# Start-up of the first projection: the first column tile of x, the norm_g load and the PE warm-up count are rearranged over the queues and engines

A Trainium2 kernel in raw Bass, reviewed for correctness before it was run.

## The reference

~~~python
import math
import jax, jax.numpy as jnp
from jax import lax
import numpy as np
D_MODEL = 1024
BATCH = 1
SEQ = 1024
DEPTH = 1
N_MIXERS = 3
CHUNK = 64
Q_BLOCK = 128
RMS_EPS = 1e-6
LN_EPS = 1e-5
CONV_WIDTH = D_MODEL
CONV_K = 31
FOX_HEAD_DIM = 64
FOX_HEADS = D_MODEL // FOX_HEAD_DIM
FOX_WIDTH = FOX_HEADS * FOX_HEAD_DIM
SSM_WIDTH = D_MODEL
SSM_GROUP = 16
SSM_GROUPS = SSM_WIDTH // SSM_GROUP
SSM_STATE = 64
DT_MIN = 1e-3
DT_MAX = 1e-1
N_CONV_LAYERS = len(range(0, DEPTH, N_MIXERS))
N_FOX_LAYERS = len(range(1, DEPTH, N_MIXERS))
N_SSM_LAYERS = len(range(2, DEPTH, N_MIXERS))
kernel_name = "interleaved_conv_fox_s5_trunk"
def rms_norm(x, g):
    xf = x.astype(jnp.float32)
    y = xf * lax.rsqrt(jnp.mean(xf * xf, axis=-1, keepdims=True) + RMS_EPS)
    return (y * g.astype(jnp.float32)).astype(x.dtype)
def head_rms(x, g):
    xf = x.astype(jnp.float32)
    return xf * lax.rsqrt(jnp.mean(xf * xf, axis=-1, keepdims=True) + RMS_EPS) * g.astype(jnp.float32)
def conv_mixer(h, w_in, conv_w, conv_b, ln_g, ln_b, w_out):
    z = h @ w_in
    a, b, gate = jnp.split(z, 3, axis=-1)
    u = a * jax.nn.sigmoid(b)
    u = lax.conv_general_dilated(
        u, conv_w[:, None, :], window_strides=(1,), padding=[(CONV_K - 1, 0)],
        dimension_numbers=("NWC", "WIO", "NWC"), feature_group_count=CONV_WIDTH,
    ) + conv_b
    uf = u.astype(jnp.float32)
    mu = jnp.mean(uf, axis=-1, keepdims=True)
    var = jnp.mean(jnp.square(uf - mu), axis=-1, keepdims=True)
    uf = (uf - mu) * lax.rsqrt(var + LN_EPS) * ln_g.astype(jnp.float32) + ln_b.astype(jnp.float32)
    u = jax.nn.silu(uf).astype(h.dtype) * jax.nn.silu(gate)
    return u @ w_out
def fox_mixer(h, w_in, f_bias, q_g, k_g, w_out):
    bsz, seq, _ = h.shape
    z = h @ w_in
    q, k, v, gate, f_logit = jnp.split(
        z, [FOX_WIDTH, 2 * FOX_WIDTH, 3 * FOX_WIDTH, 4 * FOX_WIDTH], axis=-1)
    shp = (bsz, seq, FOX_HEADS, FOX_HEAD_DIM)
    q = head_rms(q.reshape(shp), q_g)
    k = head_rms(k.reshape(shp), k_g)
    v = v.reshape(shp).astype(jnp.float32)
    log_f = jax.nn.log_sigmoid(f_logit.astype(jnp.float32) + f_bias.astype(jnp.float32))
    cum = jnp.cumsum(log_f, axis=1).transpose(0, 2, 1)
    scale = 1.0 / math.sqrt(FOX_HEAD_DIM)
    outs = []
    for blk in range(seq // Q_BLOCK):
        q0 = blk * Q_BLOCK
        q1 = q0 + Q_BLOCK
        s = jnp.einsum("bqhd,bkhd->bhqk", q[:, q0:q1], k[:, :q1]) * scale
        decay = cum[:, :, q0:q1, None] - cum[:, :, None, :q1]
        causal = jnp.arange(q0, q1)[:, None] >= jnp.arange(q1)[None, :]
        s = jnp.where(causal, s + decay, -jnp.inf)
        p = jax.nn.softmax(s, axis=-1)
        outs.append(jnp.einsum("bhqk,bkhd->bqhd", p, v[:, :q1]))
    o = jnp.concatenate(outs, axis=1).reshape(bsz, seq, FOX_WIDTH).astype(h.dtype)
    o = o * jax.nn.silu(gate)
    return o @ w_out
def _complex_affine_combine(e1, e2):
    a1r, a1i, b1r, b1i = e1
    a2r, a2i, b2r, b2i = e2
    ar = a2r * a1r - a2i * a1i
    ai = a2r * a1i + a2i * a1r
    br = a2r * b1r - a2i * b1i + b2r
    bi = a2r * b1i + a2i * b1r + b2i
    return (ar, ai, br, bi)
def ssm_mixer(h, w_in, log_dt, a_re, a_im, b_re, b_im, c_re, c_im, d_skip, w_glu, b_glu, w_out):
    bsz, seq, _ = h.shape
    f32 = jnp.float32
    z = h @ w_in
    u, gate = jnp.split(z, 2, axis=-1)
    uf = u.astype(f32)
    a_re = a_re.astype(f32)
    a_im = a_im.astype(f32)
    dt = jnp.exp(log_dt.astype(f32))[:, None]
    mag = jnp.exp(a_re * dt)
    ang = a_im * dt
    abar_re = mag * jnp.cos(ang)
    abar_im = mag * jnp.sin(ang)
    den = a_re * a_re + a_im * a_im
    nr = abar_re - 1.0
    ni = abar_im
    zr = ((nr * a_re + ni * a_im) / den)[..., None]
    zi = ((ni * a_re - nr * a_im) / den)[..., None]
    b_re = b_re.astype(f32)
    b_im = b_im.astype(f32)
    bb_re = zr * b_re - zi * b_im
    bb_im = zr * b_im + zi * b_re
    ug = uf.reshape(bsz, seq, SSM_GROUPS, SSM_GROUP)
    bu_re = jnp.einsum("bsgc,gpc->sbgp", ug, bb_re)
    bu_im = jnp.einsum("bsgc,gpc->sbgp", ug, bb_im)
    ar_t = jnp.broadcast_to(abar_re, (seq, 1, SSM_GROUPS, SSM_STATE))
    ai_t = jnp.broadcast_to(abar_im, (seq, 1, SSM_GROUPS, SSM_STATE))
    _, _, xr, xi = lax.associative_scan(
        _complex_affine_combine, (ar_t, ai_t, bu_re, bu_im), axis=0)
    y = (jnp.einsum("sbgp,gcp->bsgc", xr, c_re.astype(f32))
         - jnp.einsum("sbgp,gcp->bsgc", xi, c_im.astype(f32)))
    y = y.reshape(bsz, seq, SSM_WIDTH) + d_skip.astype(f32) * uf
    g = jax.nn.gelu(y)
    y = g * jax.nn.sigmoid(g @ w_glu.astype(f32) + b_glu.astype(f32))
    y = y.astype(h.dtype) * jax.nn.silu(gate)
    return y @ w_out
def setup_inputs(seed: int = 0) -> dict:
    key = jax.random.key(seed)
    ks = jax.random.split(key, 32)
    nrm = jax.random.normal
    D = D_MODEL
    x = nrm(ks[0], (BATCH, SEQ, D), jnp.float32)
    norm_g = 1.0 + 0.02 * nrm(ks[1], (DEPTH, D), jnp.float32)
    a_w_in = nrm(ks[2], (N_CONV_LAYERS, D, 3 * CONV_WIDTH), jnp.float32) * D ** -0.5
    a_conv_w = nrm(ks[3], (N_CONV_LAYERS, CONV_K, CONV_WIDTH), jnp.float32) * CONV_K ** -0.5
    a_conv_b = 0.02 * nrm(ks[4], (N_CONV_LAYERS, CONV_WIDTH), jnp.float32)
    a_ln_g = 1.0 + 0.02 * nrm(ks[5], (N_CONV_LAYERS, CONV_WIDTH), jnp.float32)
    a_ln_b = 0.02 * nrm(ks[6], (N_CONV_LAYERS, CONV_WIDTH), jnp.float32)
    a_w_out = nrm(ks[7], (N_CONV_LAYERS, CONV_WIDTH, D), jnp.float32) * CONV_WIDTH ** -0.5
    b_w_in = nrm(ks[8], (N_FOX_LAYERS, D, 4 * FOX_WIDTH + FOX_HEADS), jnp.float32) * D ** -0.5
    b_f_bias = jax.random.uniform(ks[9], (N_FOX_LAYERS, FOX_HEADS), jnp.float32, 1.0, 5.0)
    b_q_norm = 1.0 + 0.02 * nrm(ks[10], (N_FOX_LAYERS, FOX_HEAD_DIM), jnp.float32)
    b_k_norm = 1.0 + 0.02 * nrm(ks[11], (N_FOX_LAYERS, FOX_HEAD_DIM), jnp.float32)
    b_w_out = nrm(ks[12], (N_FOX_LAYERS, FOX_WIDTH, D), jnp.float32) * FOX_WIDTH ** -0.5
    G, P, Cg = SSM_GROUPS, SSM_STATE, SSM_GROUP
    c_w_in = nrm(ks[13], (N_SSM_LAYERS, D, 2 * SSM_WIDTH), jnp.float32) * D ** -0.5
    c_log_dt = jax.random.uniform(ks[14], (N_SSM_LAYERS, G), jnp.float32,
                                  math.log(DT_MIN), math.log(DT_MAX))
    c_a_re = -0.5 + 0.01 * nrm(ks[15], (N_SSM_LAYERS, G, P), jnp.float32)
    c_a_im = (jnp.pi * jnp.arange(P, dtype=jnp.float32))[None, None, :] \
        + 0.01 * nrm(ks[16], (N_SSM_LAYERS, G, P), jnp.float32)
    c_b_re = nrm(ks[17], (N_SSM_LAYERS, G, P, Cg), jnp.float32) * (2 * Cg) ** -0.5
    c_b_im = nrm(ks[18], (N_SSM_LAYERS, G, P, Cg), jnp.float32) * (2 * Cg) ** -0.5
    c_c_re = nrm(ks[19], (N_SSM_LAYERS, G, Cg, P), jnp.float32) * 0.5
    c_c_im = nrm(ks[20], (N_SSM_LAYERS, G, Cg, P), jnp.float32) * 0.5
    c_d = nrm(ks[21], (N_SSM_LAYERS, SSM_WIDTH), jnp.float32)
    c_w_glu = nrm(ks[22], (N_SSM_LAYERS, SSM_WIDTH, SSM_WIDTH), jnp.float32) * SSM_WIDTH ** -0.5
    c_b_glu = 0.02 * nrm(ks[23], (N_SSM_LAYERS, SSM_WIDTH), jnp.float32)
    c_w_out = nrm(ks[24], (N_SSM_LAYERS, SSM_WIDTH, D), jnp.float32) * SSM_WIDTH ** -0.5
    return {
        "x": x, "norm_g": norm_g,
        "a_w_in": a_w_in, "a_conv_w": a_conv_w, "a_conv_b": a_conv_b,
        "a_ln_g": a_ln_g, "a_ln_b": a_ln_b, "a_w_out": a_w_out,
        "b_w_in": b_w_in, "b_f_bias": b_f_bias, "b_q_norm": b_q_norm,
        "b_k_norm": b_k_norm, "b_w_out": b_w_out,
        "c_w_in": c_w_in, "c_log_dt": c_log_dt, "c_a_re": c_a_re, "c_a_im": c_a_im,
        "c_b_re": c_b_re, "c_b_im": c_b_im, "c_c_re": c_c_re, "c_c_im": c_c_im,
        "c_d": c_d, "c_w_glu": c_w_glu, "c_b_glu": c_b_glu, "c_w_out": c_w_out,
    }
def reference(x, norm_g,
              a_w_in, a_conv_w, a_conv_b, a_ln_g, a_ln_b, a_w_out,
              b_w_in, b_f_bias, b_q_norm, b_k_norm, b_w_out,
              c_w_in, c_log_dt, c_a_re, c_a_im, c_b_re, c_b_im, c_c_re, c_c_im,
              c_d, c_w_glu, c_b_glu, c_w_out):
    h = x
    for layer in range(DEPTH):
        kind = layer % N_MIXERS
        j = layer // N_MIXERS
        hn = rms_norm(h, norm_g[layer])
        if kind == 0:
            y = conv_mixer(hn, a_w_in[j], a_conv_w[j], a_conv_b[j], a_ln_g[j], a_ln_b[j], a_w_out[j])
        elif kind == 1:
            y = fox_mixer(hn, b_w_in[j], b_f_bias[j], b_q_norm[j], b_k_norm[j], b_w_out[j])
        else:
            y = ssm_mixer(hn, c_w_in[j], c_log_dt[j], c_a_re[j], c_a_im[j], c_b_re[j], c_b_im[j],
                          c_c_re[j], c_c_im[j], c_d[j], c_w_glu[j], c_b_glu[j], c_w_out[j])
        h = h + y
    return h
_drawn_inputs = setup_inputs
def setup_inputs(seed=0):
    import zlib
    import numpy as np
    out = dict(_drawn_inputs(seed))
    spreads = {}
    factors = {'norm_g': 5.148, 'a_conv_b': 4.271, 'a_ln_g': 6.773, 'a_ln_b': 7.998}
    for name, (base, spread) in spreads.items():
        noise = np.random.default_rng([zlib.crc32(name.encode()), seed]).standard_normal(out[name].shape)
        drawn = base * np.exp(spread * noise) if base else spread * noise
        out[name] = __import__('jax').numpy.asarray(drawn.astype(out[name].dtype))
    for name, factor in factors.items():
        out[name] = (out[name] * factor).astype(out[name].dtype)
    return out
~~~

## The kernel before

This version passed the check below.

Parts that the change does not touch are left out, as marked.

~~~python
from contextlib import ExitStack
import concourse.bass as bass
from concourse import mybir
F32 = mybir.dt.float32
F32R = mybir.dt.float32r
ALU = mybir.AluOpType
ACT = mybir.ActivationFunctionType
P = 128
HALF = 512
RMS_EPS = 1e-6
LN_EPS = 1e-5
STAGES = [("ab", 0), ("ab", 1), ("ab", 2), ("ab", 3), ("ab", 4), ("ab", 5), ("ab", 6), ("ab", 7),
          ("g", 0), ("g", 1), ("g", 2), ("g", 3), ("g", 4), ("g", 5), ("g", 6), ("g", 7)]
POOL_TILES = (1, 4)
VECTOR_TILES = (0, 2, 3, 5, 6, 7)
CHAINS = ("odd", "before", "sum")
ROUNDS = [(chain, k) for k in range(1, 16) for chain in CHAINS if (chain, k) != ("before", 15)]
SUM_LAG = 2
LAGGED = [(chain, k - SUM_LAG * (chain == "sum")) for k in range(1, 16 + SUM_LAG) for chain in CHAINS
          if 0 < k - SUM_LAG * (chain == "sum") < 15 + (chain != "before")]
LAGGED.insert(LAGGED.index(("odd", 15)) + 2, ("y_odd", 0))
SHARED_TILE = 7
SHARED = [step for step in LAGGED if step[0] not in ("before", "y_odd")] + [("less", 0), ("y_odd", 0), ("y_even", 0)]
CONV_TRANSPOSES = {(9, 1): [(2, 0), (2, 1)],
# ... lines 25 to 29 left out
MID_TRANSPOSES = {(6, 1): [("conv", 0, 0), ("conv", 0, 1)],
                  (21, 1): [("conv", 7, 0), ("conv", 7, 1)]}
STATS_AT = {10: [0], 14: [1], 19: [2]}
MEAN_SPREAD_AT = {(22, 0, 3): 0, (22, 0, 7): 1}
RSTD_SPREAD_AT = {(22, 0, 7): 0, (22, 1, 2): 1}
POOL_SCALES = {0: (1, 3, 5, 7), 1: (1, 3)}
STEPS_BY = {2: (0, 0, 0), 3: (0, 0, 12), 4: (12, 12, 29), 5: (29, 35, 41),
# ... lines 37 to 41 left out
FIRSTS_BY = {2: (0, 3), 3: (0, 3), 4: (3, 3), 5: (3, 3),
# ... lines 43 to 47 left out
FIRST_AFTER = (0, 0, 0, 14, 14, 16, 35, 36, 38, 52, 53, 55, 74, 75, 77, 93, 94)
PRODUCTS_BY = {2: (0, 0), 3: (0, 0), 4: (0, 7), 5: (10, 14),
# ... lines 50 to 54 left out
W_LO_AT = {5: 0, 6: 0, 7: 4, 8: 11, 9: 17, 10: 24, 11: 30, 12: 38, 13: 44, 14: 47,
           15: 53, 16: 61, 17: 67, 18: 74, 19: 81, 20: 88, 21: 95, 22: 103, 23: 108}
BOTH_AT = ((0, 5), (0, 6), (11, 9), (24, 11), (38, 12), (47, 15), (61, 17), (74, 19))
HALF_ORDER = {0: (1, 0), 1: (1, 0), 4: (1, 0), 5: (1, 0)}
RAW_ORDER = ((0, 1), (0, 0), (1, 0))
ROW_ORDER = (4, 5, 6, 7, 0, 1, 2, 3)
ROWS_BEFORE = {2: (4,), 3: (5,), 4: (6,), 5: (7,)}
DIAGS_BEFORE = {5: (4, 5, 6), 6: (7,)}
SPREAD_AT = {1: (0, 4), 0: (3, 0, 3)}
CK = 4
V_SOURCE = ((0, 0), (4, 0), (0, 0), (4, 1), (4, 1), (0, 1), (4, 0))
V_SLOT = ((0, 0), (4, 0), (0, 1), (4, 1), (0, 0), (4, 0), (0, 1))
V_SUM = {2: 0, 5: 1, 4: 2, 6: 3}
W_OPS = [("lo", 0, 0), ("lo", 0, 1), ("lo", 1, 0), ("lo", 1, 1),
# ... lines 69 to 71 left out
W_OP = {op: n + 1 for n, op in enumerate(W_OPS)}
W_BY_VECTOR = {("+11", 4, 0): 1, ("+11", 4, 1): 2, ("lo", 3, 0): 3, ("lo", 3, 1): 4}
W_IN_A = (1, 2, 4, 6)
W_PAUSES = {("22-12", 2, 0): CK, ("lo", 2, 0): 2 * CK, ("21-", 3, 0): 4 * CK, ("12-11", 5, 0): 5 * CK, ("lo", 6, 0): 7 * CK}
CONTINUES = {3: 2, 4: 0, 6: 5}
ADDS = (("11",), ("11",), ("22",), ("21",), ("21", "12", "22"), ("22",), ("12",))
POSTS = [(b, part, q) for b in (1, 0, 2, 3, 4, 5, 6) for q in range(4 + (b == 6))
         for part in (("22", "12") if (b, q) == (5, 3) else ADDS[b])]
POST = {post: n + 1 for n, post in enumerate(POSTS)}
EARLIER_ADD = {(b, part, q): max([n for b2, part2, q2 in POSTS if (part2, q2) == (part, min(q, 3))
                                  for n in [POST[b2, part2, q2]] if n < POST[b, part, q]], default=None)
               for b, part, q in POSTS}
FIRST_PIECES = ((0, 0), (1, 0), (0, 1), (1, 1))
PIECES_BEFORE = {0: (0,), 1: (1,), 4: (2,), 5: (3,)}
FIRST_TERMS = ((0, 0, 0), (0, 0, 2), (1, 0, 0), (0, 0, 1), (1, 0, 1), (0, 1, 0), (1, 1, 0), (1, 0, 2),
               (0, 1, 2), (1, 1, 2), (0, 1, 1), (1, 1, 1))
WARM_UPS = 10
def gated_conv_layer(nc, x, x_t, w_in, w_out, per_channel, identity, out):
    T, D = x.shape
    NT, KC = T // P, D // P
    HT = (per_channel.shape[1] // KC - 4) // 2
    PAD = HT - 1
    NH = T // HALF
    TPH = HALF // P
    UNITS = [m for kind, j in STAGES for m in ([("b", j), ("a", j)] if kind == "ab" else [("g", j)])]
    NU = len(UNITS)
    PART = {"a": 0, "b": 1, "g": 2}
    Q = HALF // 2
    STEPS = [(j, *step) for j in VECTOR_TILES
             for step in (SHARED if j == SHARED_TILE else [*LAGGED, ("less", 0), ("y_even", 0)])]
    STEP = {step: n + 1 for n, step in enumerate(STEPS)}
    STEP_END = {j: STEP[j, "y_even", 0] for j in VECTOR_TILES}
    FIRSTS = [(j, chain) for j in VECTOR_TILES for chain in CHAINS if (j, chain) != (SHARED_TILE, "before")]
    FIRST = {first: n + 1 for n, first in enumerate(FIRSTS)}
    SUMS = [(j, *step) for j in POOL_TILES for step in [*ROUNDS, ("less", 0), ("y_odd", 0), ("y_even", 0)]]
    SUMS += [(SHARED_TILE, "before", k) for k in range(1, HT - 1)]
    SUM = {step: n + 1 for n, step in enumerate(SUMS)}
    SUM_END = {j: SUM[j, "y_even", 0] for j in POOL_TILES}
    PRODUCTS = [(j, chain, k) for j in POOL_TILES
                for chain, k in [*((chain, 0) for chain in CHAINS), *ROUNDS]]
    PRODUCTS += [(SHARED_TILE, "before", k) for k in range(HT - 1)]
    PRODUCT = {product: n + 1 for n, product in enumerate(PRODUCTS)}
    PRODUCT_END = {j: PRODUCT[j, "sum", HT - 1] for j in POOL_TILES}
    SLOTTED = [product for product in PRODUCTS if product[2] > 0 or product[0] == SHARED_TILE]
    SUM[SHARED_TILE, "before", 0] = SUM[SHARED_TILE, "before", 1]
    ctx = ExitStack()
    with ctx:
        def sb(name, shape, dt=F32, into=ctx):
            return into.enter_context(nc.sbuf_tensor(name, shape, dt))
        def sem(name):
            return ctx.enter_context(nc.semaphore(name))
        nat = sb("nat", [P, NT, D])
        x_hi = sb("x_hi", [P, KC, T], F32R)
        x_lo = sb("x_lo", [P, KC, T], F32R)
        sgate = sb("sgate", [P, KC, T])
        raw = sb("raw", [P, 2, KC * P])
        chan = sb("chan", [P, KC * (2 * HT + 4)])
        ident = sb("ident", [P, P])
        ones = sb("ones", [P, P])
# ... lines 131 to 138 left out
        bias_twice = sb("bias_twice", [P, KC])
        norm_g, conv_b, ln_g, ln_b = (chan[:, KC * i:KC * (i + 1)] for i in range(4))
        w_even = chan[:, 4 * KC:KC * (4 + HT)].rearrange("p (j k) -> p j k", k=HT)
        w_odd = chan[:, KC * (4 + HT):KC * (4 + 2 * HT)].rearrange("p (j k) -> p j k", k=HT)
        sig = sb("sig", [P, 2, HALF])
        first = ExitStack()
# ... lines 145 to 159 left out
        acc = ctx.enter_context(nc.psum_tensor("acc", [P, 4, HALF], F32))
        mm = ctx.enter_context(nc.psum_tensor("mm", [P, 4, HALF], F32))
        chan_in = sem("chan_in")
        ident_in = sem("ident_in")
        table_ready = sem("table_ready")
        xt_in = [[sem(f"xt_in{h}{k}") for k in range(KC)] for h in range(NH)]
        x_in = [sem(f"x_in{t}") for t in range(NT)]
        raw_in = [sem(f"raw_in{i}") for i in range(2)]
        x_sq_in = [sem(f"x_sq_in{t}") for t in range(NT)]
        sumsq_ready = sem("sumsq_ready")
        ones_ready = sem("ones_ready")
        diag_ready = [sem(f"diag_ready{h}") for h in range(NH)]
        rms_all_ready = sem("rms_all_ready")
        hn_ready = sem("hn_ready")
        xlo_pool = sem("xlo_pool")
        exponent_ready = sem("exponent_ready")
        pads_ready = sem("pads_ready")
        ms_ready = sem("ms_ready")
        rms_ready = sem("rms_ready")
        norm_in = sem("norm_in")
        w_first_in = [sem(f"w_first_in{i}") for i in range(4)]
        w_first_hi = sem("w_first_hi")
        w_first_lo = sem("w_first_lo")
        xhi_raw = sem("xhi_raw")
        xlo_raw = sem("xlo_raw")
        sig_scaled = sem("sig_scaled")
        xhi_ready = sem("xhi_ready")
        rms_copied = sem("rms_copied")
        whi_ready = sem("whi_ready")
        w3lo_ready = sem("w3lo_ready")
        wlo_ready = sem("wlo_ready")
        unit_ready = {k: sem(f"{k}_ready") for k in "abg"}
        g_read = sem("g_read")
        sig_ready = sem("sig_ready")
        u_ready = sem("u_ready")
# ... lines 195 to 227 left out
        PASSES = [(0, 1), (1, 1), (0, 0), (1, 0), (2, 0), (3, 0), (2, 1), (3, 1)]
        PASSES += [(m, h) for m in range(4, NU) for h in half_order(m)]
        JOBS = []
# ... lines 231 to 234 left out
        TURN = {job: n % 4 for n, job in enumerate(JOBS)}
        LATE = [("unit", m, h) for m, h in PASSES if m >= NU - 2]
        for n, job in enumerate(LATE):
            TURN[job] = TURN[LATE[n % 2]]
        GATED = [("gated", k, h) for h in range(NH) for k in range(KC)]
        FREE = [bank for bank in range(4) if bank not in (TURN[LATE[0]], TURN[LATE[1]])]
        for n, job in enumerate(GATED):
            TURN[job] = FREE[n % 2]
        BANK, EARLIER, LAST = TURN, {}, {}
# ... lines 244 to 246 left out
        CONV_JOBS = [(j, h) for kind, j, h in JOBS if kind == "conv"]
        CT = {jh: n + 1 for n, jh in enumerate(CONV_JOBS)}
        CONV_ORDER = [j for j, h in CONV_JOBS if h == 0]
        DVE_SCALES = [(k, h) for h in range(NH) for k in range(KC) if k not in POOL_SCALES[h]]
        Z_COUNT = {(k, h): sum(len(POOL_SCALES[i]) for i in range(h)) + POOL_SCALES[h].index(k) + 1
                   for h in range(NH) for k in POOL_SCALES[h]}
        Z_COUNT.update({kh: n + 1 for n, kh in enumerate(DVE_SCALES)})
        LEFT = [BANK[LATE[2]], BANK[LATE[3]]]
        def y_half(k, h):
            return nat[:, k, :].rearrange("p (s n) -> p s n", s=2)[:, :, Q * h:Q * (h + 1)]
        def by_parity(columns):
            return columns.rearrange("p (s q) -> p s q", s=2)
        def y_part(j, parity):
            return nat[:, j, parity * HALF:(parity + 1) * HALF]
        def norm_spread(h, what):
            return acc[:, 2 * h + what, :]
# ... lines 263 to 274 left out
        def v_raw(b, k):
            k0, h = V_SOURCE[b]
            return sgate[:, k0 + k, half(h)]
        def v_pair(b, k):
            k0, h = V_SLOT[b]
            return x_hi[:, k0 + k, half(h)], x_lo[:, k0 + k, half(h)]
        def product_bank(b, q):
            if b == 6 and q >= TPH - 1:
# ... lines 283 to 288 left out
        def continued(b, q):
            return CONTINUES.get(b) if (b, q) not in ((6, TPH - 1), (6, TPH)) else None
        def piece_columns(b, q):
            if b == 6 and q >= TPH - 1:
# ... lines 293 to 298 left out
        def out_part(part, t, cols=slice(0, HALF)):
            row, n = TPH * (part[0] == "2") + t, int(part[1]) - 1
            return nat[:, row, n * HALF + cols.start:n * HALF + cols.stop]
        def bank(job):
            return mm[:, BANK[job], :]
        def release(job):
# ... lines 305 to 316 left out
            return v_ready, KC * h + n + 1
        def wait_bank(pe, job):
            if EARLIER[job]:
                pe.wait_ge(*release(EARLIER[job]))
        def arrival(j, h):
            return NH * j + 1 + half_order(UNITS.index(("a", j))).index(h)
        def col_order(h, k):
            return KC * (1 - h) + k
        def rms_count(t):
# ... lines 326 to 349 left out
        def terms(hi1, lo1, hi2, lo2):
            return ((hi1, hi2), (hi1, lo2), (lo1, hi2))
        def half(h):
            return slice(h * HALF, (h + 1) * HALF)
        def diag(h, i):
            return sgate[:, TPH * h + i, 0:P]
        def wait_lo(engine, h, k):
            engine.wait_ge(xlo_pool, col_order(h, k) + 1)
        block = ctx.enter_context(nc.Block())
        @block.sync
        def _(sp):
            def load_rows(t):
                sp.dma_start(sgate[:, t, :], x[t * P:(t + 1) * P, :]).then_inc(x_sq_in[t], 16)
            def load_columns(h, k):
                sp.dma_start(nat[:, k, half(h)], x_t[h, k]).then_inc(xt_in[h][k], 16)
            def load_weights(m):
                kind, j = UNITS[m]
                sp.dma_start(raw[:, m % 2, :], w_in[PART[kind], j]).then_inc(raw_in[m % 2], 16)
            def load_first_weights(i):
                m, part = FIRST_PIECES[i]
                kind, j = UNITS[m]
                cols = first_columns(part)
                sp.dma_start(raw[:, m, cols], w_in[PART[kind], j, :, cols]).then_inc(w_first_in[i], 16)
            for k in range(KC):
                for i in PIECES_BEFORE.get(k, ()):
                    load_first_weights(i)
                load_columns(1, k)
            sp.dma_start(chan[:, KC:], per_channel[:, KC:]).then_inc(chan_in, 16)
            sp.dma_start(ident[:], identity).then_inc(ident_in, 16)
            for k in range(KC):
                for t in ROWS_BEFORE.get(k, ()):
                    load_rows(t)
                load_columns(0, k)
                if k == 5:
                    sp.wait_ge(w_first_lo, 3)
                    load_weights(2)
            for t in range(TPH):
                load_rows(t)
                if t == 2:
                    sp.wait_ge(w_first_lo, 4)
                    load_weights(3)
            for m in range(4, NU):
# ... lines 392 to 399 left out
            def load_x(h):
                for t in range(TPH * h, TPH * (h + 1)):
                    sp.wait_ge(actv_ready, KC + t + 1)
                    sp.dma_start(nat[:, t, :], x[t * P:(t + 1) * P, :]).then_inc(x_in[t], 16)
            def store(part, t, cols=slice(0, HALF)):
                row, n = TPH * (part[0] == "2") + t, int(part[1]) - 1
# ... lines 406 to 452 left out
        def _(pe):
            def spread_rms(h):
                for i in range(TPH):
                    pe.wait_ge(diag_ready[h], i + 1)
                    ins = nc.tensor.matmul(rms_spread(h)[:, i * P:(i + 1) * P], ones[:], diag(h, i), start=True, stop=True)
                ins.then_inc(rms_all_ready, 1)
            def unit_terms(m, h, k):
                for i, (w, xx) in enumerate(terms(w_hi, w_lo, x_hi, x_lo)):
                    ins = nc.tensor.matmul(bank(("unit", m, h)), w[:, m % 3, k, :], xx[:, k, half(h)],
                                           start=(k == 0 and i == 0), stop=(k == KC - 1 and i == 2))
                if k == KC - 1:
                    ins.then_inc(unit_ready[UNITS[m][0]], 1)
            def raw_term(m, h, k, i):
                piece = FIRST_PIECES.index((m, k // (KC // 2))) + 1
                if i == 0:
                    if h == 1:
                        pe.wait_ge(w_first_hi, piece)
                    pe.wait_ge(xhi_raw, col_order(h, k) + 1)
                elif i == 1:
                    pe.wait_ge(xlo_raw, col_order(h, k) + 1)
                elif h == 1:
                    pe.wait_ge(w_first_lo, piece)
                w, xx = terms(w_hi, w_lo, x_hi, x_lo)[i]
                return nc.tensor.matmul(bank(("unit", m, h)), w[:, m, k, :], xx[:, k, half(h)],
                                        start=(k == 0 and i == 0), stop=(k == KC - 1 and i == 2))
            def project_raw(h):
                if h == 1:
                    for m, k, i in FIRST_TERMS:
                        raw_term(m, 1, k, i)
                for k in range(2 if h == 1 else 0, KC):
                    for m in range(2):
                        for i in range(3):
                            ins = raw_term(m, h, k, i)
# ... lines 486 to 492 left out
            def project(m, h):
                if m == 3:
                    pe.wait_ge(w3lo_ready, 1)
                else:
                    pe.wait_ge(wlo_ready, max(m - 2, 1))
                wait_bank(pe, ("unit", m, h))
                for k in range(KC):
                    if k == KC // 2:
                        transpose_middle(m, h)
                    if (m, h) in ((2, 1), (4, 0)):
                        wait_lo(pe, h, k)
                    if (m, h, k) == SPREAD_AT[0]:
                        spread_rms(0)
# ... lines 506 to 510 left out
            def transpose_conv(j, h):
                wait_bank(pe, ("conv", j, h))
                if j in STEP_END:
                    pe.wait_ge(steps_done, STEP_END[j])
                else:
                    pe.wait_ge(sums_done, SUM_END[j])
                for i in range(TPH):
                    start = Q * h + P * (i % 2)
# ... lines 519 to 521 left out
            def spread_mean(h):
                pe.wait_ge(mv_ready, TPH * (h + 1))
                for i in range(TPH):
                    ins = nc.tensor.matmul(norm_spread(h, 0)[:, i * P:(i + 1) * P],
# ... lines 526 to 528 left out
            def spread_rstd(h):
                pe.wait_ge(rstd_ready, h + 1)
                for i in range(TPH):
                    t = TPH * h + i
# ... lines 533 to 535 left out
            def product_terms(b, q, k):
                k0, h = V_SLOT[b]
                rows = slice(h * HALF + min(q, TPH - 1) * P, h * HALF + (min(q, TPH - 1) + 1) * P)
                for i, (v, w) in enumerate(terms(x_hi, x_lo, *wb[b % 4])):
                    ins = nc.tensor.matmul(product_bank(b, q), v[:, k0 + k, rows], w[:, k, piece_columns(b, q)],
                                           start=(k == 0 and i == 0 and continued(b, q) is None),
                                           stop=(k == CK - 1 and i == 2),
                                           skip_group_check=continued(b, q) is not None)
                if k == CK - 1:
                    ins.then_inc(product_ready, 1)
            def wait_operands(b, k):
                pe.wait_ge(vlo_ready, CK * b + k + 1)
                if b == 3:
                    pe.wait_ge(wb_late, W_BY_VECTOR["lo", b, k // 2])
                else:
                    pe.wait_ge(wb_done, W_OP["lo", b, k // 2])
            def read_norm(h, what):
                if what == 0:
                    pe.wait_ge(y_centred, KC * (h + 1))
                else:
                    pe.wait_ge(z_dve, Z_COUNT[max(kh for kh in DVE_SCALES if kh[1] == h)])
                    pe.wait_ge(rstd_copied, h + 1)
            def out_product(b):
                for q in range(TPH + (b == 6)):
                    if b == 0 and q < 2 or b == 1 and q < 2:
                        read_norm(b, q)
                    elif b == 0:
                        pe.wait_ge(*release(LAST[LEFT[q - 2]]))
                    elif b == 1:
                        pe.wait_ge(post_done, POST[1, "11", q - 2])
                    elif b == 2 and q < 2:
                        pe.wait_ge(*release(LAST[FREE[q]]))
                    elif b == 6 and q >= TPH - 1:
                        pe.wait_ge(post_done, POST[4, ADDS[4][-1], q - TPH + 1])
                    else:
                        earlier = {2: 1, 3: 2, 4: 0, 5: 3, 6: 5}[b]
                        pe.wait_ge(post_done, POST[earlier, ADDS[earlier][-1], q])
                    for k in range(CK):
                        if q == 0:
                            wait_operands(b, k)
                        product_terms(b, q, k)
            pe.wait_ge(ones_ready, 1)
            for _ in range(WARM_UPS):
                nc.tensor.matmul(acc[:, TPH - 1, 0:P], ones[:], ones[:], start=True, stop=True)
            for h in half_order(0):
                project_raw(h)
            for m, h in PASSES[4:]:
                project(m, h)
                for jh in CONV_TRANSPOSES.get((m, h), []):
                    transpose_conv(*jh)
            for b in range(7):
                out_product(b)
        @block.scalar
        def _(act):
            act.dma_start(chan[:, 0:KC], per_channel[:, 0:KC]).then_inc(norm_in, 16)
            def square(t):
                act.wait_ge(x_sq_in[t], 16)
                nc.scalar.activation(sgate[:, t, :], sgate[:, t, :], ACT.Square,
                                     accum_out=mean_sq[:, t:t + 1]).then_inc(sumsq_ready, 1)
            def split_raw(h, k):
                act.wait_ge(xt_in[h][k], 16)
                nc.scalar.activation(x_hi[:, k, half(h)], nat[:, k, half(h)], ACT.Copy,
                                     scale=norm_g[:, k:k + 1]).then_inc(xhi_raw, 1)
            def split_first(i):
                m, part = FIRST_PIECES[i]
                act.wait_ge(w_first_in[i], 16)
                nc.scalar.activation(w_hi[:, m, first_ks(part), :].rearrange("p k n -> p (k n)"),
                                     raw[:, m, first_columns(part)], ACT.Copy).then_inc(w_first_hi, 1)
            def rms_diagonal(t):
                act.wait_ge(ident_in, 16)
# ... lines 606 to 615 left out
            def split_x(h, k):
                act.wait_ge(hn_ready, col_order(h, k) + 1)
                act.wait_ge(unit_ready["a"], arrival(1 - h, h))
                nc.scalar.activation(x_hi[:, k, half(h)], nat[:, k, half(h)], ACT.Copy).then_inc(xhi_ready, 1)
            def split_w(m):
                act.wait_ge(raw_in[m % 2], 16 * (m // 2))
# ... lines 622 to 701 left out
                    k0, h = V_SOURCE[b]
                    act.wait_ge(v_ready, KC * h + k0 + k + 1)
                if b in (2, 3):
                    count_used(NU - 1)
                if b > 3:
                    act.wait_ge(product_ready, product_count(b - 4, TPH - 1))
                nc.scalar.activation(v_pair(b, k)[0], v_raw(b, k), ACT.Copy).then_inc(vhi_ready, 1)
            act.wait_ge(exponent_ready, 1)
            nc.scalar.activation(sig[:, 0, 0:1], half_neg[:, 0:1], ACT.Sigmoid).then_inc(table_ready, 1)
            split_first(0)
            act.wait_ge(norm_in, 16)
            for k in range(KC):
                if k > 0:
                    for i in PIECES_BEFORE.get(k, ()):
                        split_first(i)
                split_raw(1, k)
            split_raw(0, 0)
            split_raw(0, 1)
            square(4)
            split_raw(0, 2)
            square(5)
            split_raw(0, 3)
            square(6)
            split_raw(0, 4)
            square(7)
            for k in range(5, KC):
                split_raw(0, k)
            split_w(2)
            copy_rms(1)
            square(0)
            sigmoid_scaled(0, 1)
# ... lines 733 to 816 left out
            for b in (5, 6):
                for k in range(CK):
                    split_v(b, k)
                for i in range(2):
                    split_w_out(b, i)
        @block.vector
        def _(dve):
            nc.vector.memset(ones[:], 1.0).then_inc(ones_ready, 1)
            nc.vector.memset(half_neg[:], -0.5).then_inc(exponent_ready, 1)
            nc.vector.memset(u[:, :, :, 0:PAD], 0.0).then_inc(pads_ready, 1)
            nc.vector.memset(pool_before[:, 0:1], 0.0).then_inc(pads_ready, 1)
            dve.wait_ge(pads_ready, 2)
            def rms_diagonal(t):
                dve.wait_ge(ident_in, 16)
                dve.wait_ge(rms_ready, rms_count(t))
                nc.vector.tensor_scalar(diag(t // TPH, t % TPH), ident[:], rms[:, t:t + 1], None,
                                        ALU.mult).then_inc(diag_ready[t // TPH], 1)
            def make_hn(h, k):
                if k == 0:
                    dve.wait_ge(rms_copied, NH - h)
                dve.wait_ge(xt_in[h][k], 16)
                nc.vector.scalar_tensor_tensor(nat[:, k, half(h)], nat[:, k, half(h)], norm_g[:, k:k + 1],
                                               rms_spread(h), ALU.mult, ALU.mult).then_inc(hn_ready, 1)
            def split_raw(h, k):
                dve.wait_ge(xhi_raw, col_order(h, k) + 1)
                nc.vector.scalar_tensor_tensor(x_lo[:, k, half(h)], nat[:, k, half(h)], norm_g[:, k:k + 1],
                                               x_hi[:, k, half(h)].bitcast(F32), ALU.mult,
                                               ALU.subtract).then_inc(xlo_raw, 1)
            def split_first(i):
                m, part = FIRST_PIECES[i]
                dve.wait_ge(w_first_hi, i + 1)
                nc.vector.tensor_tensor(w_lo[:, m, first_ks(part), :].rearrange("p k n -> p (k n)"),
                                        raw[:, m, first_columns(part)],
                                        w_hi[:, m, first_ks(part), :].rearrange("p k n -> p (k n)").bitcast(F32),
                                        ALU.subtract).then_inc(w_first_lo, 1)
            def finish_w_lo():
                dve.wait_ge(whi_ready, 2)
                nc.vector.tensor_tensor(w_lo[:, 0, :, :].rearrange("p k n -> p (k n)"), raw[:, 1, :],
                                        w_hi[:, 0, :, :].rearrange("p k n -> p (k n)").bitcast(F32),
                                        ALU.subtract).then_inc(w3lo_ready, 1)
            def scale_gate(j, h):
                dve.wait_ge(unit_ready["b"], arrival(j, h))
                dve.wait_ge(rms_copied, NH - h)
                if j:
                    dve.wait_ge(u_ready, arrival(j - 1, h))
                nc.vector.tensor_tensor(sig[:, h, :], bank(("unit", 2 * j, h)), pconv[:, h, :],
                                        ALU.mult).then_inc(sig_scaled, 1)
            def conv_in_raw(j, h):
                dve.wait_ge(sig_scaled, 3 * RAW_ORDER.index((j, h)) + 2)
                nc.vector.tensor_tensor(sig[:, h, :], rms_spread(h), sig[:, h, :], ALU.mult).then_inc(sig_scaled, 1)
                conv_in(2 * j + 1, h)
            def conv_in(m, h):
# ... lines 869 to 874 left out
                if j >= 4:
                    if j - 4 in STEP_END:
                        dve.wait_ge(steps_done, STEP[j - 4, "sum", HT - 1])
                    else:
                        dve.wait_ge(prod_ready, PRODUCT_END[j - 4])
                nc.vector.tensor_tensor(u[:, j % 4, 0:2, PAD + h * Q:PAD + (h + 1) * Q],
                                        bank(("unit", m, h)).rearrange("p (s q) -> p s q", q=Q),
                                        sig[:, h, :].rearrange("p (s q) -> p s q", q=Q), ALU.mult).then_inc(u_ready, 1)
            def step(n):
                j, chain, k = STEPS[n]
                if chain == "less":
                    dve.wait_ge(steps_done, STEP[j, "sum", HT - 1])
                    ins = nc.vector.tensor_tensor(y_part(j, 0), chain_bank(j, "sum"), odd_sum[:], ALU.subtract)
                elif chain == "y_odd":
                    dve.wait_ge(steps_done, STEP[j, "odd", HT - 1])
# ... lines 890 to 892 left out
                    if j == SHARED_TILE:
                        dve.wait_ge(sums_done, SUM[j, "before", HT - 2])
                        before = pool_sum("before")
                    ins = nc.vector.tensor_tensor(y_part(j, 1), before, odd_sum[:], ALU.add)
                elif chain == "y_even":
                    dve.wait_ge(steps_done, STEP[j, "less", 0])
                    before = pool_sum("before") if j == SHARED_TILE else chain_bank(j, "before")
                    ins = nc.vector.tensor_tensor(y_part(j, 0)[:, 1:HALF], y_part(j, 0)[:, 1:HALF],
                                                  before[:, 0:HALF - 1], ALU.subtract)
                else:
# ... lines 903 to 907 left out
                    if (chain, k) == ("odd", HT - 1):
                        dst = odd_sum[:]
                    ins = nc.vector.scalar_tensor_tensor(dst, chain_in(j, chain, k), tap(j, chain, k),
                                                         chain_bank(j, chain), ALU.mult, ALU.add)
                ins.then_inc(steps_done, 1)
            def take_stats(g, tiles=range(NT)):
                dve.wait_ge(ct_copied, max(CT[j, tiles[-1] // TPH] for j in CONV_ORDER[2 * g:2 * g + 2]))
                for t in tiles:
                    nc.vector.bn_stats(stats[:, t, g, :], rows[:, t, :]).then_inc(stats_ready, 1)
            def moments(h):
                dve.wait_ge(stats_ready, NT * (KC // 2 - 1) + TPH * (h + 1))
                for t in range(TPH * h, TPH * (h + 1)):
                    nc.vector.bn_aggr(mean_var[:, t, :],
                                      stats[:, t, :, :].rearrange("p g s -> p (g s)")).then_inc(mv_ready, 1)
            def centre(k, h):
                dve.wait_ge(mean_spread, h + 1)
                nc.vector.tensor_tensor(y_half(k, h), y_half(k, h), by_parity(norm_spread(h, 0)),
                                        ALU.subtract).then_inc(y_centred, 1)
            def add_11(i):
                dve.wait_ge(wo_in[1][i], 48)
                dve.wait_ge(wb_done, W_OP["lo", 2, i])
                nc.vector.tensor_tensor(w_raw("a", i), w_raw("a", i), w_raw("b", i), ALU.add).then_inc(wb_late, 1)
            def finish_wb_lo(b, i):
                dve.wait_ge(wb_hi, 2 * b + i + 1)
                hi, lo = w_pair(b, i)
                nc.vector.tensor_tensor(lo, w_source(b, i), hi.bitcast(F32), ALU.subtract).then_inc(wb_late, 1)
            def scale(k, h):
                if k in POOL_SCALES[h]:
                    return
                dve.wait_ge(rstd_copied, h + 1)
                dve.wait_ge(y_centred, KC * h + k + 1)
                nc.vector.tensor_tensor(y_half(k, h), y_half(k, h), by_parity(norm_spread(h, 1)),
                                        ALU.mult).then_inc(z_dve, 1)
            def gate(k, h):
                n = KC * h + k
                dve.wait_ge(actv_ready, n + 1)
                dve.wait_ge(g_read, NH * k + h + 1)
                nc.vector.tensor_tensor(sgate[:, k, half(h)], bank(("gated", k, h)), sgate[:, k, half(h)],
                                        ALU.mult).then_inc(v_ready, 1)
            def split_v(b, k):
                dve.wait_ge(vhi_ready, CK * b + k + 1)
                hi, lo = v_pair(b, k)
                nc.vector.tensor_tensor(lo, v_raw(b, k), hi.bitcast(F32), ALU.subtract).then_inc(vlo_ready, 1)
            def sum_v(b, k):
                if b == 2:
# ... lines 953 to 963 left out
                else:
                    dve.wait_ge(vsum_ready, vsum_count(4, k))
                    dve.wait_ge(vlo_ready, CK + k + 1)
                    operands = v_raw(1, k), v_raw(4, k), ALU.subtract
                nc.vector.tensor_tensor(v_raw(b, k), *operands).then_inc(vsum_ready, 1)
            def post(b, part, q):
                dve.wait_ge(product_ready, product_count(b, q))
                tile = min(q, TPH - 1)
                earlier = EARLIER_ADD[b, part, q]
                if earlier is None:
                    dve.wait_ge(x_in[TPH * (part[0] == "2") + tile], 16)
                else:
                    dve.wait_ge(post_done, earlier)
                total = out_part(part, tile, piece_columns(b, q))
                nc.vector.tensor_tensor(total, product_bank(b, q), total, ALU.add).then_inc(post_done, 1)
            def posts(b, columns=range(TPH + 1)):
                for post_b, part, q in POSTS:
                    if post_b == b and q in columns:
                        post(b, part, q)
            split_first(0)
            dve.wait_ge(norm_in, 16)
            for k in range(KC):
                if k > 0:
                    for i in PIECES_BEFORE.get(k, ()):
                        split_first(i)
                split_raw(1, k)
            for k in range(KC):
                if k == 4:
                    dve.wait_ge(chan_in, 16)
                    nc.vector.tensor_tensor(w_sum[:], w_even, w_odd, ALU.add).then_inc(taps_ready, 1)
                    nc.vector.tensor_tensor(bias_twice[:], conv_b, conv_b, ALU.add).then_inc(taps_ready, 1)
                for t in DIAGS_BEFORE.get(k, ()):
                    rms_diagonal(t)
                split_raw(0, k)
            scale_gate(0, 1)
            for k in range(2):
# ... lines 1000 to 1099 left out
        def _(pool):
            def inverse_deviation(h):
                part = slice(TPH * h, TPH * (h + 1))
                pool.wait_ge(mv_ready, TPH * (h + 1))
                nc.gpsimd.tensor_scalar(var_eps[:, part], mean_var[:, part, 1], 1.0, LN_EPS, ALU.mult,
                                        ALU.add).then_inc(veps_ready, 1)
                pool.wait_ge(veps_ready, h + 1)
# ... lines 1107 to 1117 left out
            def finish_x_lo(h, k):
                pool.wait_ge(xhi_ready, col_order(h, k) + 1)
                nc.gpsimd.tensor_tensor(x_lo[:, k, half(h)], nat[:, k, half(h)], x_hi[:, k, half(h)].bitcast(F32),
                                        ALU.subtract).then_inc(xlo_pool, 1)
# ... lines 1122 to 1126 left out
            def scale(k, h):
                pool.wait_ge(rstd_copied, h + 1)
                pool.wait_ge(y_centred, KC * h + k + 1)
                nc.gpsimd.tensor_tensor(y_half(k, h), y_half(k, h), by_parity(rstd_row(h)), ALU.mult).then_inc(z_pool, 1)
            def w_out_op(what, b, i):
                source = w_source(b, i)
# ... lines 1133 to 1216 left out
def kernel(**inputs):
# ... lines 1218 to 1223 left out
    T, D = x.shape
    KC = D // P
# ... lines 1226 to 1243 left out
    aps = [nc.dram_tensor(k, v.shape, F32, kind="ExternalInput").ap() for k, v in arrays.items()]
    out = nc.dram_tensor("y", [T, D], F32, kind="ExternalOutput").ap()
# ... lines 1246 to 1250 left out
~~~

## The change

The change shortens the path to the first real matmul. The first tile of transposed x is loaded from the scalar queue, while `norm_g` moves to the sync queue, so the two transfers are issued side by side. VectorE computes the high part of that tile itself and signals it with `x0_hi_ready`, so ScalarE can start on the first weights and the later tiles. Waits on `xhi_raw` drop by one to match, and two warm-up matmuls are removed.

~~~diff
--- before.py
+++ after.py
@@ -84,9 +84,9 @@
 FIRST_PIECES = ((0, 0), (1, 0), (0, 1), (1, 1))
 PIECES_BEFORE = {0: (0,), 1: (1,), 4: (2,), 5: (3,)}
 FIRST_TERMS = ((0, 0, 0), (0, 0, 2), (1, 0, 0), (0, 0, 1), (1, 0, 1), (0, 1, 0), (1, 1, 0), (1, 0, 2),
                (0, 1, 2), (1, 1, 2), (0, 1, 1), (1, 1, 1))
-WARM_UPS = 10
+WARM_UPS = 8
 def gated_conv_layer(nc, x, x_t, w_in, w_out, per_channel, identity, out):
     T, D = x.shape
     NT, KC = T // P, D // P
     HT = (per_channel.shape[1] // KC - 4) // 2
@@ -175,8 +175,9 @@
         exponent_ready = sem("exponent_ready")
         pads_ready = sem("pads_ready")
         ms_ready = sem("ms_ready")
         rms_ready = sem("rms_ready")
+        x0_hi_ready = sem("x0_hi_ready")
         norm_in = sem("norm_in")
         w_first_in = [sem(f"w_first_in{i}") for i in range(4)]
         w_first_hi = sem("w_first_hi")
         w_first_lo = sem("w_first_lo")
@@ -372,9 +373,12 @@
                 sp.dma_start(raw[:, m, cols], w_in[PART[kind], j, :, cols]).then_inc(w_first_in[i], 16)
             for k in range(KC):
                 for i in PIECES_BEFORE.get(k, ()):
                     load_first_weights(i)
-                load_columns(1, k)
+                if k == 0:
+                    sp.dma_start(chan[:, 0:KC], per_channel[:, 0:KC]).then_inc(norm_in, 16)
+                else:
+                    load_columns(1, k)
             sp.dma_start(chan[:, KC:], per_channel[:, KC:]).then_inc(chan_in, 16)
             sp.dma_start(ident[:], identity).then_inc(ident_in, 16)
             for k in range(KC):
                 for t in ROWS_BEFORE.get(k, ()):
@@ -466,9 +470,12 @@
                 piece = FIRST_PIECES.index((m, k // (KC // 2))) + 1
                 if i == 0:
                     if h == 1:
                         pe.wait_ge(w_first_hi, piece)
-                    pe.wait_ge(xhi_raw, col_order(h, k) + 1)
+                    if (h, k) == (1, 0):
+                        pe.wait_ge(x0_hi_ready, 1)
+                    else:
+                        pe.wait_ge(xhi_raw, col_order(h, k))
                 elif i == 1:
                     pe.wait_ge(xlo_raw, col_order(h, k) + 1)
                 elif h == 1:
                     pe.wait_ge(w_first_lo, piece)
@@ -586,9 +593,9 @@
             for b in range(7):
                 out_product(b)
         @block.scalar
         def _(act):
-            act.dma_start(chan[:, 0:KC], per_channel[:, 0:KC]).then_inc(norm_in, 16)
+            act.dma_start(nat[:, 0, half(1)], x_t[1, 0]).then_inc(xt_in[1][0], 16)
             def square(t):
                 act.wait_ge(x_sq_in[t], 16)
                 nc.scalar.activation(sgate[:, t, :], sgate[:, t, :], ACT.Square,
                                      accum_out=mean_sq[:, t:t + 1]).then_inc(sumsq_ready, 1)
@@ -713,9 +720,9 @@
             for k in range(KC):
                 if k > 0:
                     for i in PIECES_BEFORE.get(k, ()):
                         split_first(i)
-                split_raw(1, k)
+                    split_raw(1, k)
             split_raw(0, 0)
             split_raw(0, 1)
             square(4)
             split_raw(0, 2)
@@ -837,9 +844,10 @@
                 dve.wait_ge(xt_in[h][k], 16)
                 nc.vector.scalar_tensor_tensor(nat[:, k, half(h)], nat[:, k, half(h)], norm_g[:, k:k + 1],
                                                rms_spread(h), ALU.mult, ALU.mult).then_inc(hn_ready, 1)
             def split_raw(h, k):
-                dve.wait_ge(xhi_raw, col_order(h, k) + 1)
+                if (h, k) != (1, 0):
+                    dve.wait_ge(xhi_raw, col_order(h, k))
                 nc.vector.scalar_tensor_tensor(x_lo[:, k, half(h)], nat[:, k, half(h)], norm_g[:, k:k + 1],
                                                x_hi[:, k, half(h)].bitcast(F32), ALU.mult,
                                                ALU.subtract).then_inc(xlo_raw, 1)
             def split_first(i):
@@ -979,10 +987,13 @@
             def posts(b, columns=range(TPH + 1)):
                 for post_b, part, q in POSTS:
                     if post_b == b and q in columns:
                         post(b, part, q)
+            dve.wait_ge(norm_in, 16)
+            dve.wait_ge(xt_in[1][0], 16)
+            nc.vector.tensor_scalar(x_hi[:, 0, half(1)], nat[:, 0, half(1)], norm_g[:, 0:1], None,
+                                    ALU.mult).then_inc(x0_hi_ready, 1)
             split_first(0)
-            dve.wait_ge(norm_in, 16)
             for k in range(KC):
                 if k > 0:
                     for i in PIECES_BEFORE.get(k, ()):
                         split_first(i)
~~~

## The check

The check is the build for the chip, then a run in the instruction-level simulator with its race detector on. The run must end, and the outputs must be finite and agree with the reference within bounds. The ways it can end:

A. it passes
B. a data race: two accesses to the same memory (SBUF, PSUM or DRAM) that nothing orders, a PSUM bank conflict among them
C. a semaphore race: a wait that different increments can meet, or an increment or clear that is not ordered with a wait and can change what the wait sees
D. deadlock or hang: instructions wait on each other for ever, whether the build finds the cycle, the simulator stops, or the run times out
E. NaN or inf turns up in an output or on the way
F. wrong values: finite, but they differ from the reference by more than the check allows
G. a read of memory that was never written or still holds another tile's data, or an access out of bounds
H. the build refuses the kernel: no space, an operand or instruction that the hardware rules do not allow, or a check of the builder such as low-precision accumulation
I. the chip stops the program with an error

## The review, before the run

**Same-engine read after write on `x_hi[:, 0, half(1)]` (highest risk).** VectorE now writes this region with `nc.vector.tensor_scalar(x_hi[:, 0, half(1)], ...)`, which increments `x0_hi_ready`. Next comes `split_first(0)`. Then `split_raw(1, 0)` reads the same bytes as `x_hi[:, k, half(h)].bitcast(F32)`.

Before the change, ScalarE wrote them and `dve.wait_ge(xhi_raw, col_order(h, k) + 1)` ordered the read. Now `if (h, k) != (1, 0):` skips the wait, and VectorE never waits on `x0_hi_ready`; only the PE does.

An indirect order was looked for. The only wait between write and read is `dve.wait_ge(w_first_hi, i + 1)` with i = 0. ScalarE meets it after `w_first_in[0]` alone, without looking at `x0_hi_ready`. So only program order on VectorE links the write to the read.

The Trainium skill's page "VectorE: DVE Perf Modes" says the pipeline flush is not a visibility fence and that a same-engine read after write wants a semaphore. It also reports that one intervening VectorE op removed the stale read on silicon. The `tensor_tensor` in `split_first(0)` is such an op, so the value may well be right. The race detector is a separate matter.

The passing version guards such pairs even across intervening ops:
- `dve.wait_ge(pads_ready, 2)` follows VectorE's own memsets.
- `"y_even"` waits for `STEP[j, "less", 0]`.
- `scale` waits on `y_centred`, and `post` waits on `post_done`.
- `scale_gate` waits on `u_ready` merely to rewrite `sig`.

The new pair lacks this guard.

**`xhi_raw` counts.** ScalarE skips (1,0), so (1,k) brings the count to k. Tile (0,k) brings it to 7 + k + 1 = 8 + k. The new wait `col_order(h, k)` gives k for h = 1 and 8 + k for h = 0. Both agree, and the final count is 15. No visible wait keeps the old numbering.

**`x0_hi_ready`.** It has one increment. The PE waits for 1 before the first term of either unit m at (1,0). Safe.

**`xlo_raw`.** VectorE still makes all 16 increments in the same order, so `col_order(h, k) + 1` stays right.

**DMA semaphores.** `xt_in[1][0]` receives 16 once, from the scalar queue; the sync loop skips `load_columns(1, 0)`. `norm_in` receives 16 once, from sync. VectorE waits on both before its `tensor_scalar`, and ScalarE still waits on `norm_in` before `split_raw(1, 1)`. The two DMAs into `chan` cover disjoint columns.

**Deadlock.** VectorE's new `tensor_scalar` needs, beyond the `pads_ready` increments of VectorE's own memsets, only two unconditional DMAs. `split_first(0)` on ScalarE needs only its weight DMA and, ahead of it, `exponent_ready` from VectorE's second memset. Sync first waits at `w_first_lo` 3, after all the needed loads are issued. No cycle.

**Later reuse.** `split_x(1, 0)` overwrites this `x_hi` region after `unit_ready["a"]`. The PE increments that after using both `x0_hi_ready` and `xlo_raw`, so the write and both kinds of read are ordered. `make_hn(1, 0)` overwrites `nat` after the PE chain through `rms_copied`, and VectorE has passed `unit_ready["b"]` by then.

**Operands and numerics.** The `tensor_scalar` call has the form already used in `rms_diagonal`. F32R output from VectorE already occurs in `x_lo`. The low part is the product minus whatever was stored, so the split is consistent.

**Warm-ups.** Eight instead of ten matmuls into `acc[:, TPH - 1, 0:P]` touch no semaphore. The change adds one more semaphore.

The place that deserves the least trust is the skipped VectorE wait in `split_raw(1, 0)`.

A 0.22, B 0.70, C 0.01, D 0.02, E 0.01, F 0.02, G 0.01, H 0.01, I 0.00

Forecast: B.

## The result

The version failed with a data race.

~~~text
RaceCondition: Single-core race (core 0)
READ(x_hi) without proper synchronization with prior op WRITE(x_hi) which is DVE instruction #5, but this READ is only synchronized with DVE instructions through #4.
Prior Instruction I-2904 : DVE TensorScalarPtr wait:S[xt_in10]>=16 out=[dt.float32r@x_hi_set+512:[[8192, 128], [1, 512]]] in=[dt.float32@nat_set+512:[[8192, 128], [1, 512]], dt.float32@chan_set:[[288, 128], [1, 1]]] op0=AluOpType.mult reverse0=False op1=AluOpType.bypass reverse1=False apply_transpose=False is_tensor_scalar_addr=False is_scalar_tensor_tensor=False is_tensor_tensor_scan=False negate_second_output=False  update:S[x0_hi_ready]++1
Current Instruction I-2907 : DVE TensorScalarPtr out=[dt.float32r@x_lo_set+512:[[8192, 128], [1, 512]]] in=[dt.float32@nat_set+512:[[8192, 128], [1, 512]], dt.float32@chan_set:[[288, 128], [1, 1]], dt.float32@x_hi_set+512:[[8192, 128], [1, 512]]] op0=AluOpType.mult reverse0=False op1=AluOpType.subtract reverse1=False apply_transpose=False is_tensor_scalar_addr=False is_scalar_tensor_tensor=True is_tensor_tensor_scan=False negate_second_output=False  update:S[xlo_raw]++1
~~~

## The repair

A later version passed the same check. Against the failing version:

~~~diff
--- before.py
+++ after.py
@@ -839,19 +839,21 @@
                 nc.vector.tensor_scalar(diag(t // TPH, t % TPH), ident[:], rms[:, t:t + 1], None,
                                         ALU.mult).then_inc(diag_ready[t // TPH], 1)
             def make_hn(h, k):
                 if k == 0:
                     dve.wait_ge(rms_copied, NH - h)
                 dve.wait_ge(xt_in[h][k], 16)
                 nc.vector.scalar_tensor_tensor(nat[:, k, half(h)], nat[:, k, half(h)], norm_g[:, k:k + 1],
                                                rms_spread(h), ALU.mult, ALU.mult).then_inc(hn_ready, 1)
             def split_raw(h, k):
-                if (h, k) != (1, 0):
+                if (h, k) == (1, 0):
+                    dve.wait_ge(x0_hi_ready, 1)
+                else:
                     dve.wait_ge(xhi_raw, col_order(h, k))
                 nc.vector.scalar_tensor_tensor(x_lo[:, k, half(h)], nat[:, k, half(h)], norm_g[:, k:k + 1],
                                                x_hi[:, k, half(h)].bitcast(F32), ALU.mult,
                                                ALU.subtract).then_inc(xlo_raw, 1)
             def split_first(i):
                 m, part = FIRST_PIECES[i]
                 dve.wait_ge(w_first_hi, i + 1)
                 nc.vector.tensor_tensor(w_lo[:, m, first_ks(part), :].rearrange("p k n -> p (k n)"),
                                         raw[:, m, first_columns(part)],
~~~

## Why

The fault is a read after write inside one engine's queue with no semaphore between the two. VectorE writes the first column tile's high part with `nc.vector.tensor_scalar(x_hi[:, 0, half(1)], ...)` and signals `x0_hi_ready`. It then runs `split_first(0)`, and after that `split_raw(1, 0)`, which reads the same bytes as `x_hi[:, k, half(h)].bitcast(F32)`.

Before the change ScalarE made the write, and `dve.wait_ge(xhi_raw, col_order(h, k) + 1)` ordered VectorE's read after it. The change moved the producer to VectorE and put `if (h, k) != (1, 0):` in front of the wait. The only engine that waits on `x0_hi_ready` is then the PE.

The numbers in the message follow from the code. VectorE's block opens with four memsets, instructions #1 to #4, and then `dve.wait_ge(pads_ready, 2)`. The second increment of `pads_ready` belongs to the fourth memset, so VectorE is synchronised through #4.

The new `tensor_scalar` is #5. Between that write and the read, VectorE meets one wait, `dve.wait_ge(w_first_hi, i + 1)` with i = 0. ScalarE satisfies it from `split_first(0)`, which waits only on `w_first_in[0]`. ScalarE's one earlier wait, on `exponent_ready`, proves VectorE's second memset, and ScalarE does not look at `x0_hi_ready` first. That wait therefore says nothing about #5.

The tool reports exactly this: "this READ is only synchronized with DVE instructions through #4". The printed reader has no wait of its own. Writer and reader both name `x_hi_set+512` with 512 columns on 128 partitions, which is tile 0, half 1.

The repair gives `split_raw` a wait for that tile: `if (h, k) == (1, 0):` followed by `dve.wait_ge(x0_hi_ready, 1)`. The increment hangs on the `tensor_scalar` itself, so it fires on that instruction's completion, and the read cannot start before the write is done.

This is a cure, not a way to silence the checker: it restores the producer-to-consumer edge that the change dropped. It cannot deadlock, because the producer stands earlier in the same queue and needs, beyond the `pads_ready` increments of VectorE's own memsets, only `norm_in` and `xt_in[1][0]`, both filled by DMAs issued without a prior wait. The `else` branch keeps the wait on `xhi_raw` with `col_order(h, k)` as it was.

The rest of the change stays in the passing version and has no part in the fault. That covers the eight warm-ups, the exchange of the two loads between the sync and scalar queues, the PE's wait on `x0_hi_ready`, and the lowered `xhi_raw` counts.

The failing run does not show whether its simulated values were correct, because the detector stopped it. They also do not show how much time the added wait costs.

## On a chip

The Trainium skill's page "VectorE: DVE Perf Modes" says that VectorE's pipeline flush does not make a same-engine read after write safe, and that the back-to-back pairs it measured without a semaphore read stale data, in whole or in part, on trn2. The same page reports that one intervening VectorE op removed the effect, and `split_first(0)` places one here, so the value would probably be right, though by timing and not by any ordering the code states. A stale read would put a wrong `x_lo` tile into the first projection; no chip run is shown.

## The review in hindsight

The review forecast B and named both the pair and the missing edge. The deciding step was to follow the single wait between write and read back to its source: "ScalarE meets it after `w_first_in[0]` alone, without looking at `x0_hi_ready`." That ruled out an indirect order through ScalarE and left program order alone.

It then compared the new pair with same-engine pairs that the passing version guards, such as `dve.wait_ge(pads_ready, 2)` after VectorE's own memsets. That kept the intervening op from being taken as an ordering.

The review left 0.22 on A and did not settle whether the detector would accept an intervening op; the run shows that it did not accept this one. The count recheck of `xhi_raw`, `xlo_raw` and the DMA semaphores held up, since the repair touches none of those numbers and the repaired version passed.

## What to carry to other kernels

When, off TensorE, a producer moves from one engine to the engine that consumes its result, as here to VectorE, and no remaining wait proves its completion, the old cross-engine wait must become a wait that does, or an explicit drain; it must not simply be dropped. Program order on VectorE did not count for the race detector as an ordering of this read after write, even with another VectorE instruction in between. For every wait that a change makes conditional or removes, trace the waits that remain before the read and ask which instruction's completion each one proves.
